# A change to a kernel

A Trainium2 kernel in Tile. Each change is traced through the code before it is run; then its result is given, and at the end why.

## The inputs

From the reference program:

~~~python
D_MODEL = 2048
BATCH = 1
SEQ = 256
DEPTH = 1
DEC_BATCH = 1
DEC_SEQ = 32
PAST_LEN = 128
CHUNK = 64
N_HEADS = 16
QK_NOPE = 128
QK_ROPE = 64
V_HEAD = 128
Q_LORA = 512
KV_LORA = 512
POOL_WINDOWS = (2, 4, 8, 16)
POOL_GROUPS = len(POOL_WINDOWS)
POOL_WIDTH = D_MODEL // 2
POOL_GC = POOL_WIDTH // POOL_GROUPS
POOL_HIST = max(POOL_WINDOWS) - 1
D_FF = 5632
N_BRANCH = 2
D_IN = POOL_WIDTH + Q_LORA + KV_LORA + QK_ROPE + N_BRANCH * D_MODEL
ROPE_THETA = 10000.0
EPS = 1e-6
Q_BLOCK = 128
SM_SCALE = (QK_NOPE + QK_ROPE) ** -0.5
NEG_INF = -1e30
kernel_name = 'hybrid_pool_mla_macaron_stream_step'
_first_inputs = setup_inputs
_narrow_inputs = setup_inputs
~~~

The reference program's inputs, by name, type and shape:

~~~text
x_prompt: float32 [1, 256, 2048]
x_sample: float32 [1, 32, 2048]
cache_ckv: float32 [1, 1, 128, 512]
cache_krope: float32 [1, 1, 128, 64]
state_pool: float32 [1, 1, 15, 1024]
g_ffn1: float32 [1, 2048]
w1_gate: float32 [1, 2048, 5632]
w1_up: float32 [1, 2048, 5632]
w1_down: float32 [1, 5632, 2048]
g_mix: float32 [1, 2048]
w_in: float32 [1, 2048, 6208]
g_q_lat: float32 [1, 512]
g_kv_lat: float32 [1, 512]
w_uq: float32 [1, 512, 16, 192]
w_uk: float32 [1, 512, 16, 128]
w_uv: float32 [1, 512, 16, 128]
w_o_attn: float32 [1, 2048, 2048]
w_pool: float32 [1, 4, 256, 256]
pool_scale: float32 [1, 1024]
w_pool_out: float32 [1, 1024, 2048]
w_out: float32 [1, 2048, 2048]
g_ffn2: float32 [1, 2048]
w2_gate: float32 [1, 2048, 5632]
w2_up: float32 [1, 2048, 5632]
w2_down: float32 [1, 5632, 2048]
g_final: float32 [2048]
~~~

## The kernel

This version passes the check below.

~~~python
from contextlib import ExitStack
import concourse.bass as bass
import concourse.tile as tile
from concourse import mybir
from concourse.masks import make_identity
from concourse._compat import with_exitstack
F32 = mybir.dt.float32
F32R = mybir.dt.float32r
AF = mybir.ActivationFunctionType
ALU = mybir.AluOpType
AX = mybir.AxisListType
P = 128
D = 2048
KD = D // P
SEQ = 256
DEC = 32
T = SEQ + DEC
PAST = 128
S = T + PAST
FF = 5632
KF = FF // P
HEADS = 16
NOPE = 128
ROPE = 64
LAT = 512
KL = LAT // P
WINDOWS = (2, 4, 8, 16)
HIST = 15
EPS = 1e-6
SCALE = (NOPE + ROPE) ** -0.5
CHUNKS = ((0, 11), (11, 22), (22, 33), (33, 44))
TB = T // 3
T_BUFS = 78
RAW_BUFS = 5
SPLIT_BUFS = 4
LOAD_AHEAD = 5
SPLIT_AHEAD = 2
PIECE = 512
WARM = 7
@with_exitstack
def kernel_body(ctx: ExitStack, tc: tile.TileContext, i, o):
    nc = tc.nc
    pe, dve, act, pool, sp = nc.tensor, nc.vector, nc.scalar, nc.gpsimd, nc.sync
    cst = ctx.enter_context(tc.tile_pool(name="cst", bufs=1))
    tp = ctx.enter_context(tc.tile_pool(name="tp", bufs=T_BUFS))
    wraw = ctx.enter_context(tc.tile_pool(name="wraw", bufs=RAW_BUFS))
    wsp = ctx.enter_context(tc.tile_pool(name="wsp", bufs=SPLIT_BUFS))
    sm = ctx.enter_context(tc.tile_pool(name="sm", bufs=4))
    b2 = ctx.enter_context(tc.tile_pool(name="b2", bufs=2))
    b3 = ctx.enter_context(tc.tile_pool(name="b3", bufs=3))
    b4 = ctx.enter_context(tc.tile_pool(name="b4", bufs=4))
    psa = ctx.enter_context(tc.tile_pool(name="psa", bufs=8, space=bass.MemoryType.PSUM))
    hspill = tc.dram_tile([KD, P, T], F32, name="hspill")
    def col(name, dt=F32):
        return tp.tile([P, T], dt, tag="t", name=name)
    def acc():
        return psa.tile([P, 512], F32, tag="acc", name="acc")
    def f(ap):
        return ap.bitcast(F32)
    steps = []
    due = []
    now = [0]
    queued = []
    piece = [None]
    packed = set()
    def step(fn, src=None, n=0, load=None, split=None):
        if src is not None and load is None and queued:
            load = queued.pop(0)
        steps.append((src, n, fn, load, split, piece[0]))
    def later(lag, fn):
        due.append((now[0] + lag, fn))
    def run():
        weighted = [k for k, s in enumerate(steps) if s[0] is not None]
        raws, splits = {}, {}
        at = [0, 0, 0]
        def load_to(n):
            while at[0] < min(n, len(weighted)):
                k = weighted[at[0]]
                src, m, _, extra, _, _ = steps[k]
                if extra is not None:
                    extra()
                raw = wraw.tile([P, 1024], F32, tag="raw", name="raw")
                sp.dma_start(out=raw[:, :m], in_=src)
                raws[k] = raw
                at[0] += 1
        def split_some(n, count):
            while at[1] < min(n, len(weighted)) and count:
                k = weighted[at[1]]
                m, extra = steps[k][1], steps[k][4]
                if k not in splits:
                    if extra is not None:
                        extra()
                    splits[k] = (wsp.tile([P, 1024], F32R, tag="whi", name="whi"),
                                 wsp.tile([P, 1024], F32R, tag="wlo", name="wlo"))
                    at[2] = 0
                c = slice(at[2], m if steps[k][5] is None else min(m, at[2] + steps[k][5]))
                if k in packed:
                    hi, raw = (w[:, c].rearrange("p (j c) -> p j c", c=P) for w in (splits[k][0], raws[k]))
                    split_into(hi[:, :, :64], hi[:, :, 64:], raw[:, :, :64])
                else:
                    split_into(splits[k][0][:, c], splits[k][1][:, c], raws[k][:, c])
                at[2] = c.stop
                count -= 1
                if c.stop == m:
                    raws.pop(k)
                    at[1] += 1
        done = 0
        load_to(LOAD_AHEAD)
        start()
        for k, (src, n, fn, _, _, late) in enumerate(steps):
            now[0] = k
            load_to(done + 1 + LOAD_AHEAD)
            split_some(done + 1, 99)
            if late is None:
                split_some(done + 1 + SPLIT_AHEAD, 99)
            if src is not None:
                fn(*splits.pop(k))
                done += 1
            else:
                fn()
            ready = [d for d in due if d[0] <= k]
            due[:] = [d for d in due if d[0] > k]
            for _, g in ready:
                g()
            if late is not None:
                split_some(done + SPLIT_AHEAD, 1 if src is None else 2)
        while due:
            ready = list(due)
            due.clear()
            for _, g in ready:
                g()
    def mac(out, hi, lo, wcol, xh, xl, first, last):
        c = slice(wcol, wcol + P)
        pe.matmul(out, hi[:, c], xh, start=first, stop=False)
        pe.matmul(out, hi[:, c], xl, start=False, stop=False)
        pe.matmul(out, lo[:, c], xh, start=False, stop=last)
    def linear(blocks, xs, post, lag=1, n=T):
        st = {}
        nk = sum(b[2] for b in blocks)
        def body(k0, kn, hi, lo):
            if "ps" not in st:
                st["ps"] = acc()
                st["n"] = 0
            xh, xl = xs()
            for j in range(kn):
                mac(st["ps"][:, :n], hi, lo, j * P, xh[k0 + j], xl[k0 + j], st["n"] == 0, st["n"] == nk - 1)
                st["n"] += 1
            if st["n"] == nk:
                later(lag, lambda: post(st["ps"]))
        for src, k0, kn in blocks:
            step(lambda hi, lo, k0=k0, kn=kn: body(k0, kn, hi, lo), src, kn * P)
    def halves(w, m):
        return [(w[m, 0], 0, 8), (w[m, 1], 8, 8)]
    def split_act(src, scale_col, name):
        hi, lo = col(name + "h", F32R), col(name + "l", F32R)
        act.activation(hi, src, AF.Copy, scale=scale_col)
        dve.scalar_tensor_tensor(out=lo, in0=src, scalar=scale_col, in1=f(hi), op0=ALU.mult, op1=ALU.subtract)
        return hi, lo
    def split_into(hi, lo, src):
        act.copy(hi, src)
        dve.tensor_tensor(out=lo, in0=src, in1=f(hi), op=ALU.subtract)
    def split_dve(src, name):
        hi, lo = col(name + "h", F32R), col(name + "l", F32R)
        dve.tensor_copy(hi, src)
        dve.tensor_tensor(out=lo, in0=src, in1=f(hi), op=ALU.subtract)
        return hi, lo
    def square_into(st, src, apart=False):
        sq = col("sq")
        act.activation(sq, src, AF.Square)
        if "ss" not in st:
            st["ss"] = [sq]
        elif apart:
            st["ss"].append(sq)
        else:
            dve.tensor_tensor(out=st["ss"][0], in0=st["ss"][0], in1=sq, op=ALU.add)
    def keep_warm(n):
        ps = acc()
        for _ in range(n):
            pe.matmul(ps[:, :P], ones, ones, start=True, stop=True)
    def norm_part(st, x, first, last):
        if first:
            st["sum"] = acc()
        for j in range(3):
            pe.matmul(st["sum"][:TB, j : j + 1], x[:, j * TB : (j + 1) * TB], ones[:, 0:1],
                      start=first and j == 0, stop=last and j == 2)
    def norm_sum(st, width):
        for n in range(st.get("done", 0), len(st["ss"])):
            norm_part(st, st["ss"][n], n == 0, n == len(st["ss"]) - 1)
        ps = st["sum"]
        v = sm.tile([TB, 3], F32, tag="v", name="v")
        dve.tensor_scalar(v, ps[:TB, 0:3], 1.0 / width, EPS, op0=ALU.mult, op1=ALU.add)
        r = sm.tile([TB, 3], F32, tag="r3", name="r3")
        pool.tensor_tensor(out=r, in0=v, in1=mhalf, op=ALU.pow)
        st["r3"] = r
    def norm_spread(st, scale=1.0, copy=True):
        ps = acc()
        for j in range(3):
            pe.matmul(ps[:, j * TB : (j + 1) * TB], st["r3"][:, j : j + 1].to_broadcast([TB, P]), ident[:TB, :TB],
                      start=True, stop=True)
        if copy:
            st["r"] = col("r")
            act.activation(st["r"], ps[:, :T], AF.Copy, scale=scale)
        else:
            st["r"] = ps[:, :T]
    def rope_rows(hd):
        return slice(64 * (hd % 2), 64 * (hd % 2) + 64)
    ident = cst.tile([P, P], F32, name="ident")
    ones = cst.tile([P, P], F32, name="ones")
    mhalf = cst.tile([TB, 3], F32, name="mhalf")
    prompt_p = [[cst.tile([P, (b + 1) * P], F32, name=f"p{q}{b}") for b in range(2)] for q in range(2)]
    gains = {n: cst.tile([P, w], F32, name=n) for n, w in
             (("g1", KD), ("gm", KD), ("g2", KD), ("gf", KD), ("gq", KL), ("gkv", KL), ("psc", 8))}
    cosT = cst.tile([P, T], F32, name="cosT")
    sinT = cst.tile([P, T], F32, name="sinT")
    inv16 = cst.tile([P, 4, 16], F32, name="inv16")
    hist = cst.tile([P, 8, HIST], F32, name="hist")
    krz = [cst.tile([P, S], F32, name=f"krz{j}") for j in range(2)]
    krh = cst.tile([P, SEQ], F32R, name="krh")
    krl = [cst.tile([P, SEQ], F32R, name=f"krl{j}") for j in range(2)]
    ckvh = cst.tile([P, KL, S], F32R, name="ckvh")
    ckvl = cst.tile([P, KL, S], F32R, name="ckvl")
    ckvn = cst.tile([P, KL, P], F32R, name="ckvn")
    pfar = cst.tile([P, P], F32, name="pfar")
    pnew = cst.tile([P, P], F32, name="pnew")
    osam = cst.tile([P, P], F32, name="osam")
    h = {}
    x1, x2, x3 = ({}, {}), ({}, {}), ({}, {})
    n1, n2, n3, n4, nkv, nq = {}, {}, {}, {}, {}, {}
    def enter(k, src, gain, xs, st):
        xs[0][k], xs[1][k] = split_act(src, gain[:, k : k + 1], "x")
        square_into(st, src)
    def ffn(wg, wu, wd, xs, st, last, together=None):
        extra = [lambda: norm_sum(st, D), lambda: norm_spread(st)]
        for c, (f0, f1) in enumerate(CHUNKS):
            mid = ({}, {})
            sv = {}
            def post_g(ps, m, sv=sv):
                z = col("z")
                dve.tensor_tensor(out=z, in0=ps[:, :T], in1=st["r"], op=ALU.mult)
                sv[m] = col("s")
                act.activation(sv[m], z, AF.Silu)
            def post_u(ps, m, sv=sv, mid=mid):
                u = col("u")
                dve.tensor_tensor(out=u, in0=ps[:, :T], in1=st["r"], op=ALU.mult)
                g = col("g")
                dve.tensor_tensor(out=g, in0=u, in1=sv.pop(m), op=ALU.mult)
                mid[0][m], mid[1][m] = split_dve(g, "m")
            if together is not None and c == 0:
                f0 += 2
                together(post_g, post_u)
            for m in range(f0, f1):
                for w, post in ((wg, post_g), (wu, post_u)):
                    first = bool(extra)
                    linear(halves(w, m), lambda: xs, lambda ps, m=m, post=post: post(ps, m),
                           lag=1 if not first else 4 if w is wg else 2)
                    if first:
                        step(extra.pop(0))
            f0 = CHUNKS[c][0]
            for m in range(KD):
                blocks = []
                k = f0
                while k < f1:
                    n = min(6, f1 - k)
                    blocks.append((wd[m, :, k * P : (k + n) * P], k, n))
                    k += n
                def post_d(ps, m=m, fin=(c == len(CHUNKS) - 1)):
                    dve.scalar_tensor_tensor(out=h[m], in0=ps[:, :T], scalar=0.5, in1=h[m], op0=ALU.mult, op1=ALU.add)
                    if fin:
                        last(m)
                linear(blocks, lambda mid=mid: mid, post_d)
    def start():
        dve.memset(ones, 1.0)
        act.copy(pfar, ones)
        keep_warm(WARM)
        make_identity(nc, ident)
        dve.memset(mhalf, -0.5)
        for p in prompt_p:
            for b in range(2):
                dve.memset(p[b][0:64, b * P + 64 :], 0.0)
        for j in range(2):
            other = slice(64 - 64 * j, 128 - 64 * j)
            pool.memset(krz[j][other], 0.0)
            pool.memset(f(krl[j][other]), 0.0)
        pool.memset(pnew[64:], 0.0)
    def load_gains():
        for n in ("gm", "g2", "gf", "gq", "gkv", "psc"):
            sp.dma_start(out=gains[n], in_=i[n])
    def first_tiles(post_g, post_u):
        ps = []
        def load_x(k):
            if k == 0:
                act.dma_start(out=gains["g1"], in_=i["g1"])
            h[k] = col("h")
            sp.dma_start(out=h[k], in_=i["x"][:, k, :])
        def split_x(k):
            x1[0][k], x1[1][k] = split_act(h[k], gains["g1"][:, k : k + 1], "x")
        def body(k, hi, lo):
            if k == 0:
                ps.extend(acc() for _ in range(4))
            for j in range(4):
                mac(ps[j][:, :T], hi, lo, j * P, x1[0][k], x1[1][k], k == 0, k == KD - 1)
            square_into(n1, h[k])
            if k == KD - 1:
                for j, post in enumerate((post_g, post_g, post_u, post_u)):
                    later(6, lambda j=j, post=post: post(ps[j], j % 2))
        for k in range(KD):
            step(lambda hi, lo, k=k: body(k, hi, lo), i["ws"][k], 512, lambda k=k: load_x(k), lambda k=k: split_x(k))
        queued.append(load_gains)
        for t, n in ((cosT, "cos"), (sinT, "sin"), (inv16, "inv16"), (hist, "hist")):
            queued.append(lambda t=t, n=n: sp.dma_start(out=t, in_=i[n]))
        queued.append(lambda: [sp.dma_start(out=krz[j][rope_rows(j), T:], in_=i["krpast"][rope_rows(j)]) for j in range(2)])
    def to_mix(m):
        enter(m, h[m], gains["gm"], x2, n2)
        pool.dma_start(out=hspill[m], in_=h[m])
        del h[m]
    ffn(i["wg1"], i["wu1"], i["wd1"], x1, n1, to_mix, together=first_tiles)
    pooled = ({}, {})
    def past_latents():
        act.activation(ckvn[:, :, 2 * DEC :], ones[:, : 2 * DEC].unsqueeze(1).to_broadcast([P, KL, 2 * DEC]), AF.Copy, scale=0.0)
        for k in range(KL):
            c = b4.tile([P, PAST], F32, tag="kn", name="past")
            sp.dma_start(out=c, in_=i["ckvpast"][:, k, :])
            act.copy(ckvh[:, k, T:], c)
            dve.tensor_tensor(out=ckvl[:, k, T:], in0=c, in1=f(ckvh[:, k, T:]), op=ALU.subtract)
    def post_z(ps, j):
        g, w = j // 2, WINDOWS[j // 2]
        z = b4.tile([P, SEQ + DEC + 2 * HIST], F32, tag="kn", name="z")
        pool.memset(z[:, 0:HIST], 0.0)
        pool.tensor_copy(z[:, HIST + SEQ : 2 * HIST + SEQ], hist[:, j, :])
        parts = ((HIST, 0, SEQ), (2 * HIST + SEQ, SEQ, DEC))
        for a, t0, n in parts:
            dve.tensor_tensor(out=z[:, a : a + n], in0=ps[:, t0 : t0 + n], in1=n2["r"][:, t0 : t0 + n], op=ALU.mult)
        width = SEQ + DEC + 2 * HIST
        cur, k = z, 1
        while k < w:
            nxt = b3.tile([P, width], F32, tag="vs", name="win")
            lo = 2 * k - 1
            pool.tensor_tensor(out=nxt[:, lo:], in0=cur[:, lo:], in1=cur[:, lo - k : width - k], op=ALU.add)
            cur, k = nxt, 2 * k
        pool.dma_start(out=o["pool"][:, j, 0, :], in_=z[:, SEQ : SEQ + HIST])
        pool.dma_start(out=o["pool"][:, j, 1, :], in_=z[:, width - HIST :])
        def finish():
            pd = col("pd")
            dve.tensor_tensor(out=pd[:, 0:16], in0=cur[:, HIST : HIST + 16], in1=inv16[:, g, :], op=ALU.mult)
            dve.tensor_tensor(out=pd[:, 0:16], in0=pd[:, 0:16], in1=z[:, HIST : HIST + 16], op=ALU.subtract)
            for a, t0, n in ((HIST + 16, 16, SEQ - 16), parts[1]):
                dve.scalar_tensor_tensor(out=pd[:, t0 : t0 + n], in0=cur[:, a : a + n], scalar=1.0 / w,
                                         in1=z[:, a : a + n], op0=ALU.mult, op1=ALU.subtract)
            pooled[0][j], pooled[1][j] = split_dve(pd, "pl")
        later(3, finish)
    x2s = lambda: x2
    for j in range(8):
        linear(halves(i["wz"], j), x2s, lambda ps, j=j: post_z(ps, j), lag=4 if j == 0 else 2 if j == 1 else 1)
        if j == 0:
            step(lambda: norm_sum(n2, D))
        if j == 1:
            step(lambda: norm_spread(n2))
    vkv, vq, ckvf = {}, {}, {}
    qlat = ({}, {})
    def post_kv(ps, k):
        vkv[k] = col("vkv")
        dve.tensor_tensor(out=vkv[k], in0=ps[:, :T], in1=n2["r"], op=ALU.mult)
        square_into(nkv, vkv[k])
    def post_q(ps, k):
        v = col("vq")
        dve.tensor_tensor(out=v, in0=ps[:, :T], in1=n2["r"], op=ALU.mult)
        square_into(nq, v)
        qlat[0][k], qlat[1][k] = split_act(v, gains["gq"][:, k : k + 1], "ql")
    def rope(ps, cs, out):
        sw = col("sw")
        for q in range(4):
            a, b = 32 * q, 32 * (q ^ 1)
            act.copy(sw[a : a + 32], ps[b : b + 32, :T])
        dve.tensor_tensor(out=out, in0=ps[:, :T], in1=cs[0], op=ALU.mult)
        dve.tensor_tensor(out=sw, in0=sw, in1=cs[1], op=ALU.mult)
        dve.tensor_tensor(out=out, in0=out, in1=sw, op=ALU.add)
    def angles(r):
        cs = (col("cr"), col("sr"))
        pool.tensor_tensor(out=cs[0], in0=cosT, in1=r, op=ALU.mult)
        pool.tensor_tensor(out=cs[1], in0=sinT, in1=r, op=ALU.mult)
        return cs
    def half_linear(blocks, xs, post):
        ps = []
        def body(k0, kn, hi):
            if not ps:
                ps.append(acc())
            xh, xl = xs()
            for j in range(kn):
                for n, x in enumerate((xh, xl)):
                    pe.matmul(ps[0][:, :T], hi[:, j * P : j * P + P], x[k0 + j], start=k0 + j + n == 0,
                              stop=k0 + j == KD - 1 and n == 1)
            if k0 + kn == KD:
                later(1, lambda: post(ps[0]))
        for src, k0, kn in blocks:
            packed.add(len(steps))
            step(lambda hi, lo, k0=k0, kn=kn: body(k0, kn, hi), src, kn * P)
    def post_kr(ps):
        k, v, s = col("krn"), col("krv"), col("krs")
        for a, b in ((0, 64), (64, 0)):
            act.copy(s[a : a + 64], ps[b : b + 64, :T])
        dve.tensor_tensor(out=v, in0=ps[:, :T], in1=s, op=ALU.add)
        rope(v, angles(n2["r"]), k)
        pool.dma_start(out=o["krope"], in_=k[0:64])
        act.copy(krh, k[:, :SEQ])
        for j in range(2):
            rows = rope_rows(j)
            act.copy(krz[j][rows, :T], k[rows])
            dve.tensor_tensor(out=krl[j][rows], in0=k[rows, :SEQ], in1=f(krh[rows]), op=ALU.subtract)
    def make_ckv(k):
        c = col("ckvf")
        dve.scalar_tensor_tensor(out=c, in0=vkv[k], scalar=gains["gkv"][:, k : k + 1], in1=nkv["r"],
                                 op0=ALU.mult, op1=ALU.mult)
        split_into(ckvh[:, k, :T], ckvl[:, k, :T], c)
        pool.dma_start(out=o["ckv"][:, k, :], in_=c)
        act.copy(ckvn[:, k, 0:DEC], f(ckvh[:, k, SEQ:T]))
        act.copy(ckvn[:, k, DEC : 2 * DEC], f(ckvl[:, k, SEQ:T]))
    half_linear(halves(i["wkr"], 0), x2s, post_kr)
    for k in range(KL):
        linear(halves(i["wkv"], k), x2s, lambda ps, k=k: post_kv(ps, k))
    step(past_latents)
    for k in range(KL):
        linear(halves(i["wq"], k), x2s, lambda ps, k=k: post_q(ps, k))
        if k == 1:
            step(lambda: norm_sum(nkv, LAT))
        if k == 2:
            step(lambda: (norm_spread(nkv), [later(3 * k + 2, lambda k=k: make_ckv(k)) for k in range(KL)]))
    mixed = ({}, {})
    def pool_mix(gg, hi, lo):
        prev = None
        for g2 in range(2):
            for mt in range(2):
                ps = acc()
                j = 4 * gg + 2 * g2 + mt
                for kt in range(2):
                    kk = 4 * gg + 2 * g2 + kt
                    mac(ps[:, :T], hi, lo, ((g2 * 2 + mt) * 2 + kt) * P, pooled[0][kk], pooled[1][kk], kt == 0, kt == 1)
                if prev:
                    mix_out(*prev)
                prev = (ps, j)
        later(1, lambda: mix_out(*prev))
    def mix_out(ps, j):
        mixed[0][j], mixed[1][j] = split_act(ps[:, :T], gains["psc"][:, j : j + 1], "mx")
    ga, sb, gate = {}, {}, {}
    qcs = []
    def post_gate(ps, to, m):
        z = col("zg")
        dve.tensor_tensor(out=z, in0=ps[:, :T], in1=n2["r"], op=ALU.mult)
        to[m] = col("sg")
        act.activation(to[m], z, AF.Sigmoid)
    def post_a(ps, m):
        ga[m] = col("ga")
        dve.tensor_tensor(out=ga[m], in0=ps[:, :T], in1=gate.pop(m), op=ALU.mult)
    for m in range(KD):
        linear(halves(i["wga"], m), x2s, lambda ps, m=m: post_gate(ps, gate, m))
        if m < 2:
            step(lambda hi, lo, m=m: pool_mix(m, hi, lo), i["wpool"][m], 1024)
            continue
        if m == 2:
            step(lambda: norm_sum(nq, LAT))
        for k in range(3) if m == 2 else (m,):
            linear([(i["wpo"][k], 0, 8)], lambda: mixed, lambda ps, k=k: post_a(ps, k))
            if m == 2 and k == 1:
                step(lambda: norm_spread(nq, SCALE))
            if m == 2 and k == 2:
                step(lambda: qcs.append(angles(nq["r"])))
    for m in range(KD):
        linear(halves(i["wgb"], m), x2s, lambda ps, m=m: post_gate(ps, sb, m))
    qn, qr, kn, vt, vs = {}, {}, {}, {}, {}
    qns, qrs, kns, pr, pts = {}, {}, {}, {}, {}
    oh = ({}, {})
    def q_rope(pair, hi, lo):
        ps = acc()
        for kt in range(KL):
            mac(ps[:, :T], hi, lo, kt * P, qlat[0][kt], qlat[1][kt], kt == 0, kt == KL - 1)
        def post():
            qr[pair] = col("qr")
            rope(ps, qcs[0], qr[pair])
            def split():
                qrs[pair] = b2.tile([P, 2, P], F32R, tag="qrs", name="qrs")
                for j, (a, b) in enumerate(((0, 64), (64, 0))):
                    split_into(qrs[pair][a : a + 64, j, :], qrs[pair][b : b + 64, j, :], qr[pair][a : a + 64, P:SEQ])
            later(1, split)
        later(1, post)
    def q_nope(pair, j, hi, lo):
        ps = acc()
        for kt in range(KL):
            mac(ps[:, :T], hi, lo, (j * KL + kt) * P, qlat[0][kt], qlat[1][kt], kt == 0, kt == KL - 1)
        def post():
            hd = 2 * pair + j
            qn[hd] = col("qn")
            dve.tensor_tensor(out=qn[hd], in0=ps[:, :T], in1=nq["r"], op=ALU.mult)
            def split():
                qns[hd] = b4.tile([P, 2, P], F32R, tag="qns", name="qns")
                split_into(qns[hd][:, 0, :], qns[hd][:, 1, :], qn[hd][:, P:SEQ])
            later(1, split)
        later(1, post)
    def k_nope(pair, j, hi, lo):
        ps = acc()
        for kt in range(KL):
            mac(ps[:, :S], hi, lo, (j * KL + kt) * P, ckvh[:, kt, :], ckvl[:, kt, :], kt == 0, kt == KL - 1)
        def post():
            hd = 2 * pair + j
            kn[hd] = b4.tile([P, S], F32, tag="kn", name="kn")
            act.copy(kn[hd], ps[:, :S])
            kns[hd] = b2.tile([P, 2, SEQ], F32R, tag="kns", name="kns")
            split_into(kns[hd][:, 0, :], kns[hd][:, 1, :], ps[:, :SEQ])
        later(1, post)
    def values(pair, s, hi, lo):
        if pair not in vt:
            vt[pair] = b2.tile([P, 2, 2 * P], F32, tag="v", name="v")
            vs[pair] = b3.tile([P, 2, 2 * P], F32, tag="vs", name="vs")
        ps = acc()
        for kt in range(KL):
            c = slice(kt * 256, (kt + 1) * 256)
            first, last = kt == 0, kt == KL - 1
            if s == 3:
                a = ckvn[:, kt, :]
                pe.matmul(ps[:, :256], a, hi[:, c], start=first, stop=False)
                pe.matmul(ps[:, :256], a, lo[:, c], start=False, stop=last)
            else:
                r0 = T if s == 2 else s * P
                a, b = ckvh[:, kt, r0 : r0 + P], ckvl[:, kt, r0 : r0 + P]
                pe.matmul(ps[:, :256], a, hi[:, c], start=first, stop=False)
                pe.matmul(ps[:, :256], b, hi[:, c], start=False, stop=False)
                pe.matmul(ps[:, :256], a, lo[:, c], start=False, stop=last)
        if s == 3:
            act.copy(vs[pair][:, 1, :], ps[:, :256])
        elif s == 2:
            dve.tensor_copy(vs[pair][:, 0, :], ps[:, :256])
        elif s:
            dve.tensor_copy(vt[pair][:, 1, :], ps[:, :256])
        else:
            act.copy(vt[pair][:, 0, :], ps[:, :256])
    def softmax(parts):
        n = len(parts)
        nb = sm.tile([P, 2], F32, tag="nb", name="nb")
        su = sm.tile([P, 2], F32, tag="su", name="su")
        rs = sm.tile([P, 2], F32, tag="rs", name="rs")
        seen = []
        for b, (p, s, low, high) in enumerate(parts):
            rows = ((0, P, low),) if low == high else ((0, 64, low), (64, P, high))
            seen += [(p[r0:r1, :nk], s[r0:r1, :nk], nb[r0:r1, b : b + 1], su[r0:r1, b : b + 1]) for r0, r1, nk in rows]
        for _, s, m, _ in seen:
            dve.tensor_reduce(out=m, in_=s, axis=AX.X, op=ALU.max, negate=True)
        for p, s, m, t in seen:
            act.activation(p, s, AF.Exp, bias=m, accum_out=t)
        def divide():
            dve.reciprocal(rs[:, :n], su[:, :n])
            for b, (p, _, _, _) in enumerate(parts):
                dve.tensor_scalar_mul(out=p, in0=p, scalar1=rs[:, b : b + 1])
        later(1, divide)
    def scores(hd):
        outs = (acc()[:, :P], acc()[:, : 2 * P])
        pe.matmul(outs[0], qn[hd][:, :P], kn[hd][:, :P], start=True, stop=False)
        pe.matmul(outs[0], qr[hd // 2][:, :P], krz[hd % 2][:, :P], start=False, stop=True)
        q, k, r = qns.pop(hd), kns.pop(hd), qrs[hd // 2]
        pe.matmul(outs[1], q[:, 0, :], k[:, 0, :], start=True, stop=False)
        pe.matmul(outs[1], q[:, 0, :], k[:, 1, :], start=False, stop=False)
        pe.matmul(outs[1], q[:, 1, :], k[:, 0, :], start=False, stop=False)
        pe.matmul(outs[1], r[:, hd % 2, :], krh, start=False, stop=False)
        pe.matmul(outs[1], r[:, hd % 2, :], krl[hd % 2], start=False, stop=True)
        p = prompt_p[hd % 2]
        softmax([(p[b], outs[b], b * P + 64, b * P + P) for b in range(2)])
        pr[hd] = p
    def transposes(hd):
        p0, p1 = pr.pop(hd)
        pt = acc()
        pe.transpose(out=pt[:, 0:P], in_=p0, identity=ident)
        pe.transpose(out=pt[:, P : 2 * P], in_=p1[:, 0:P], identity=ident)
        pe.transpose(out=pt[:, 2 * P : 3 * P], in_=p1[:, P:], identity=ident)
        pts[hd] = b2.tile([P, 3 * P], F32, tag="pts", name="pts")
        act.copy(pts[hd], pt[:, : 3 * P])
    def attend(hd):
        v = vt[hd // 2]
        c = slice((hd % 2) * P, (hd % 2) * P + P)
        pt = pts.pop(hd)
        ops = acc()
        pe.matmul(ops[:, 0:SEQ], v[:, 0, c], pt[:, :SEQ], start=True, stop=False)
        pe.matmul(ops[:, P:SEQ], v[:, 1, c], pt[:, SEQ:], start=False, stop=True)
        hi, lo = col("oh", F32R), col("ol", F32R)
        oh[0][hd], oh[1][hd] = hi, lo
        act.copy(hi[:, :SEQ], ops[:, :SEQ])
        dve.tensor_tensor(out=lo[:, :SEQ], in0=ops[:, :SEQ], in1=f(hi[:, :SEQ]), op=ALU.subtract)
    def quad(n):
        return [(slice(32 * j, 32 * j + 32), 4 * n + j) for j in range(4)]
    def scores4(n):
        ps = acc()
        out = ps[:, : S - SEQ]
        for r, hd in quad(n):
            pe.matmul(out[r], qn[hd][:, SEQ:T], kn[hd][:, SEQ:], start=True, stop=False)
        for r, hd in quad(n):
            pe.matmul(out[r], qr[hd // 2][:, SEQ:T], krz[hd % 2][:, SEQ:], start=False, stop=True)
        pr["new"] = b2.tile([P, S - SEQ], F32, tag="s", name="s")
        softmax([(pr["new"], out, S - SEQ, S - SEQ)])
    def transposes4():
        p = pr.pop("new")
        pt = acc()
        pe.transpose(out=pt[:, 0:P], in_=p[:, DEC:], identity=ident)
        pe.transpose(out=pt[0:DEC, P : 2 * P], in_=p[:, :DEC], identity=ident)
        act.copy(pfar, pt[:, 0:P])
        for a in (0, DEC):
            act.copy(pnew[a : a + DEC], pt[0:DEC, P : 2 * P])
    def attend4(n):
        ps = acc()
        for r, hd in quad(n):
            c = slice((hd % 2) * P, (hd % 2) * P + P)
            pe.matmul(ps[r, :P], pfar[:, r], vs[hd // 2][:, 0, c], start=True, stop=False)
        for r, hd in quad(n):
            c = slice((hd % 2) * P, (hd % 2) * P + P)
            pe.matmul(ps[r, :P], pnew[:, r], vs[hd // 2][:, 1, c], start=False, stop=True)
        act.copy(osam, ps[:, :P])
    def spread4(n):
        ps = acc()
        pe.transpose(out=ps[:, :P], in_=osam, identity=ident)
        for r, hd in quad(n):
            hi, lo = oh[0][hd][:, SEQ:T], oh[1][hd][:, SEQ:T]
            act.copy(hi, ps[:, r])
            dve.tensor_tensor(out=lo, in0=ps[:, r], in1=f(hi), op=ALU.subtract)
    NP = HEADS // 2
    held = {}
    units = {"r": q_rope, "k": k_nope, "q": q_nope, "v": values}
    sources = {"r": ("wuqr", 512), "k": ("wuk", 1024), "q": ("wuqn", 1024), "v": ("wuv", 1024)}
    def proj(pair, *parts):
        for what, *rest in parts:
            def body(*w, what=what, rest=rest):
                if w:
                    held[what] = w
                units[what](pair, *rest, *held[what])
            n, width = sources[what]
            if rest and rest[0]:
                step(body)
            else:
                step(body, i[n][pair], width)
    mg = ({}, {})
    bps = {}
    def post_b(ps, m):
        t = col("tb")
        dve.tensor_tensor(out=t, in0=ps[:, :T], in1=sb.pop(m), op=ALU.mult)
        dve.tensor_tensor(out=t, in0=t, in1=ga.pop(m), op=ALU.add)
        mg[0][m], mg[1][m] = split_dve(t, "mg")
    def wo_part(m, half, q):
        def body(*w):
            if w:
                held[m, half] = w
            if half == q == 0:
                bps[m] = acc()
            for j in range(4 * q, 4 * q + 4):
                k = 8 * half + j
                mac(bps[m][:, :T], *held[m, half], j * P, oh[0][k], oh[1][k], k == 0, k == 15)
            if half == q == 1:
                later(1, lambda: post_b(bps.pop(m), m))
        if q:
            step(body)
        else:
            step(body, i["wo"][m, half], 1024)
    def wo_parts(*parts):
        for m, half, q in parts:
            wo_part(m, half, q)
    AHEAD = (((("r",), ("q", 0)), (("q", 1), ("v", 0), ("v", 1))),
             ((("k", 0), ("k", 1)), (("v", 2), ("v", 3))))
    FILL = ((((0, 0, 0),), ((0, 0, 1),)), (((1, 0, 0), (1, 0, 1)), ((2, 0, 0), (2, 0, 1))))
    def fill(hd, n):
        if hd // 2 + 1 < NP:
            proj(hd // 2 + 1, *AHEAD[hd % 2][n])
        else:
            wo_parts(*FILL[hd % 2][n])
    piece[0] = PIECE
    proj(0, ("r",), ("q", 0), ("q", 1), ("k", 0), ("k", 1), ("v", 0), ("v", 1), ("v", 2), ("v", 3))
    for hd in range(HEADS + 1):
        old, four = hd - 1, hd and hd % 4 == 0
        if hd:
            step(lambda old=old: transposes(old))
        if four:
            step(transposes4)
        if hd < HEADS:
            step(lambda hd=hd: scores(hd))
            if hd % 4 == 3:
                step(lambda hd=hd: scores4(hd // 4))
            fill(hd, 0)
            if hd > 4 and hd % 4 == 1:
                step(lambda hd=hd: spread4(hd // 4 - 1))
        else:
            wo_parts((3, 0, 0), (3, 0, 1))
        if hd:
            step(lambda old=old: attend(old))
        if four:
            step(lambda old=old: attend4(old // 4))
        if hd < HEADS:
            fill(hd, 1)
        else:
            wo_parts((0, 1, 0))
            step(lambda old=old: spread4(old // 4))
    wo_parts((1, 1, 0), (0, 1, 1), (1, 1, 1))
    piece[0] = None
    hre = {}
    def reload(m):
        hre[m] = col("hre")
        sp.dma_start(out=hre[m], in_=hspill[m])
    for m in range(KD):
        wo_parts(*((m, half, q) for half in range(m < 4, 2 if m > 1 else 0) for q in range(2)))
        if m >= 8:
            step(lambda m=m: [reload(2 * (m - 8)), reload(2 * (m - 8) + 1)])
    def post_out(ps, m):
        h[m] = hre[m]
        dve.tensor_tensor(out=h[m], in0=ps[:, :T], in1=h[m], op=ALU.add)
        enter(m, h[m], gains["g2"], x3, n3)
    for m in range(KD):
        linear(halves(i["wout"], m), lambda: mg, lambda ps, m=m: post_out(ps, m))
    def to_end(m):
        square_into(n4, h[m], apart=m == KD - 1)
        if m == KD - 2:
            norm_part(n4, n4["ss"][0], True, False)
            n4["done"] = 1
        act.activation(h[m], h[m], AF.Copy, scale=gains["gf"][:, m : m + 1])
    ffn(i["wg2"], i["wu2"], i["wd2"], x3, n3, to_end)
    def finish():
        keep_warm(4)
        norm_sum(n4, D)
        keep_warm(4)
        norm_spread(n4, copy=False)
        m = 0
        for k, n in enumerate((1, 1, 2, 2, 3, 3, 3, 1)):
            y = wraw.tile([P, 1024], F32, tag="raw", name="y")
            for q in range(n):
                dve.tensor_tensor(out=y[:, q * T : (q + 1) * T], in0=h[m + q], in1=n4["r"], op=ALU.mult)
            (act if k % 2 else sp).dma_start(out=o["y"][:, m : m + n, :], in_=y[:, : n * T])
            m += n
    step(lambda: None)
    step(lambda: None)
    step(finish)
    with tc.manual_schedule():
        run()
def _blocks(w):
    k, m = w.shape
    return w.reshape(k // 1024, 8, 128, m // 128, 128).transpose(3, 0, 2, 1, 4).reshape(m // 128, k // 1024, 128, 1024)
def _rows(w):
    k, m = w.shape
    return w.reshape(k // 128, 128, m // 128, 128).transpose(2, 1, 0, 3).reshape(m // 128, 128, k)
def _cols(g):
    return g.reshape(-1, 128).T
def _layout(np, a):
    a = {k: np.asarray(v) for k, v in a.items()}
    x = np.concatenate([a["x_prompt"][0], a["x_sample"][0]], axis=0)
    out = {"x": x.T.reshape(KD, 128, T).transpose(1, 0, 2)}
    for n in (1, 2):
        out[f"wg{n}"] = _blocks(a[f"w{n}_gate"][0])
        out[f"wu{n}"] = _blocks(a[f"w{n}_up"][0])
        out[f"wd{n}"] = _rows(a[f"w{n}_down"][0])
    out["ws"] = np.concatenate([a["w1_gate"][0][:, :256], a["w1_up"][0][:, :256]], axis=1).reshape(KD, 128, 512)
    w = a["w_in"][0]
    out["wz"] = _blocks(w[:, 0:1024])
    out["wq"] = _blocks(w[:, 1024:1536])
    out["wkv"] = _blocks(w[:, 1536:2048])
    kr = w[:, 2048:2112]
    out["wkr"] = _blocks(np.concatenate([kr, kr], axis=1))
    out["wga"] = _blocks(w[:, 2112:4160])
    out["wgb"] = _blocks(w[:, 4160:6208])
    def pairs(u):
        return u.reshape(4, 128, 8, 2, 128).transpose(2, 1, 3, 0, 4).reshape(8, 128, 1024)
    uq = a["w_uq"][0]
    out["wuqn"] = pairs(uq[:, :, :NOPE])
    out["wuqr"] = uq[:, :, NOPE:].reshape(4, 128, 8, 128).transpose(2, 1, 0, 3).reshape(8, 128, 512)
    out["wuk"] = pairs(a["w_uk"][0])
    out["wuv"] = a["w_uv"][0].reshape(4, 128, 8, 256).transpose(2, 1, 0, 3).reshape(8, 128, 1024)
    out["wpool"] = a["w_pool"][0].reshape(2, 2, 2, 128, 2, 128).transpose(0, 3, 1, 4, 2, 5).reshape(2, 128, 1024)
    out["wpo"] = _rows(a["w_pool_out"][0])
    out["wo"] = _blocks(a["w_o_attn"][0])
    out["wout"] = _blocks(a["w_out"][0])
    for n, g in (("g1", "g_ffn1"), ("gm", "g_mix"), ("g2", "g_ffn2"), ("gq", "g_q_lat"), ("gkv", "g_kv_lat"),
                 ("psc", "pool_scale")):
        out[n] = _cols(a[g][0])
    out["gf"] = _cols(a["g_final"])
    out["hist"] = a["state_pool"][0, 0].T.reshape(8, 128, HIST).transpose(1, 0, 2)
    out["ckvpast"] = a["cache_ckv"][0, 0].T.reshape(KL, 128, PAST).transpose(1, 0, 2)
    out["krpast"] = np.tile(a["cache_krope"][0, 0].T, (2, 1))
    half = ROPE // 2
    inv = np.float32(10000.0) ** (-np.arange(half, dtype=np.float32) * np.float32(2.0) / np.float32(ROPE))
    pos = np.concatenate([np.arange(SEQ), PAST + np.arange(DEC)]).astype(np.float32)
    ang = (pos[:, None] * inv[None, :]).T
    out["cos"] = np.tile(np.cos(ang), (4, 1))
    out["sin"] = np.tile(np.concatenate([-np.sin(ang), np.sin(ang)]), (2, 1))
    cnt = np.minimum(np.arange(16)[None, :] + 1, np.array(WINDOWS)[:, None]).astype(np.float32)
    out["inv16"] = np.broadcast_to(np.float32(1.0) / cnt, (128, 4, 16))
    return {k: np.ascontiguousarray(v, dtype=np.float32) for k, v in out.items()}
_OUTS = {"y": (128, KD, T), "ckv": (128, KL, T), "krope": (64, T), "pool": (128, 8, 2, HIST)}
def kernel(**inputs):
    import numpy as np
    import concourse.bacc as bacc
    from concourse.bass_utils import run_bass_kernel_spmd
    nc = bacc.Bacc("TRN2", target_bir_lowering=False, num_devices=1)
    arrays = _layout(np, inputs)
    i = {n: nc.dram_tensor(f"in_{n}", a.shape, F32, kind="ExternalInput").ap() for n, a in arrays.items()}
    o = {n: nc.dram_tensor(f"out_{n}", s, F32, kind="ExternalOutput").ap() for n, s in _OUTS.items()}
    with tile.TileContext(nc) as tc:
        kernel_body(tc, i, o)
    r = run_bass_kernel_spmd(nc, [{f"in_{n}": a for n, a in arrays.items()}], core_ids=[0]).results[0]
    def rows(name, width):
        v = r[f"out_{name}"]
        return v.transpose(2, 1, 0).reshape(T, width)
    y, ckv, kr = rows("y", D), rows("ckv", LAT), r["out_krope"].T
    pl = r["out_pool"].transpose(2, 3, 1, 0).reshape(2, HIST, 1024)
    return (
        y[None, :SEQ], y[None, SEQ:],
        ckv[None, None, :SEQ], kr[None, None, :SEQ], pl[None, 0:1],
        ckv[None, None, SEQ:], kr[None, None, SEQ:], pl[None, 1:2],
    )
~~~

## The check

Each version is built for the chip and then run in the instruction-level simulator with its race detector on. The run must end, and the outputs must be finite and agree with the reference within bounds. A version can fail by a data race, a semaphore race, a deadlock, NaN or inf, wrong values, a read of memory that it has not written, or a refusal by the build. The simulator fills memory that was never written with NaN and refuses most reads of bytes that still belong to an earlier tile. Tile gives a tile its slot at its first write; tiles of one tag take their slots in the order in which the code first writes them, while other ready work may be reordered; a deadlock over slots is found when the kernel is built.

## Change 1, to the kernel above

~~~diff
--- before.py
+++ after.py
@@ -30,7 +30,7 @@
 SCALE = (NOPE + ROPE) ** -0.5
 CHUNKS = ((0, 11), (11, 22), (22, 33), (33, 44))
 TB = T // 3
-T_BUFS = 78
+T_BUFS = 72
 RAW_BUFS = 5
 SPLIT_BUFS = 4
 LOAD_AHEAD = 5
~~~

### Trace

1. The diff has one hunk: `T_BUFS = 78` becomes `72`. The only user is `tp = ... bufs=T_BUFS`, whose single tag "t" serves every `col()` tile `[P, T]`. No shape, PSUM bank, index, engine or explicit semaphore is altered. SBUF use falls by 6 x 288 x 4 = 6912 bytes per partition, so space closes at once.

2. Question: does any point need more than 72 live "t" tiles? First, the early FFN. In chunks 0 to 2, `h` holds 16, `x1` holds 32, `n1["r"]` 1, and the first ten `mid` pairs 20: 69 in all. At the eleventh `post_u`, `s`, `u` and `g` make 72; after the product `s` and `u` die, and `g` with the two tiles of `split_dve` again makes 72. That fits exactly. In the last chunk `x1` is dead after its last up projection, so `to_mix` stays well lower.

3. Latent section: `x2` 32, `n2["r"]` 1, `pooled` up to 16, `vkv` 4, `qlat` 8, norm and rope temporaries a few more. That is in the sixties, and closes.

4. The `wga` loop comes next. After m=2 these stay live: `x2` 32, since `wgb` later reads all of it; `n2["r"]` 1, read by every `post_gate`; `qlat` 8, read by the later `q_rope` and `q_nope`; `nq["r"]` 1 and the two tiles of `angles(nq["r"])`, read in attention; and `mixed` 16 (eight hi and eight lo), read by each `wpo` step through m=15. The base is 32+1+8+3+16 = 60. `pooled` died at `pool_mix`; `vkv` and the `nkv` tiles died with `make_ckv`.

5. Every trip adds a `ga[m]` that lives until `post_b`. Order per trip: two `wga` steps, one `wpo` step after which `post_gate(m)` fires, then the next first `wga` step after which `post_a(m)` fires. For m=3, `post_gate` sees 60 + 3 + `zg` + `sg` = 65. For m=10, `post_gate` has 72, and `post_a(10)` has 60 + 10 + gate + new `ga` = 72. Both fit.

6. For m=11: 60 + 11 `ga`, then `z = col("zg")` is number 72. `act.activation(to[m], z, AF.Sigmoid)` must write `sg`, number 73, while reading `z`; `z` cannot be released before that activation finishes. In the old version the worst trip, m=15, needs 60+15+2 = 77, within 78, so the count agrees with the passing constant.

7. Could a later instruction on another engine free a slot? The base tiles that die soonest are `mixed`, after the `wpo` matmuls of m=15, and nothing of `x2` dies before `wgb`. The matmuls need split weights, and `split_into` starts with `act.copy(hi, src)`, queued on ScalarE behind the blocked Sigmoid. `SPLIT_AHEAD = 2` gives at most three weighted steps already split, reaching about `wpo` of m=12. The release sits three trips beyond that. ScalarE waits for a slot, TensorE waits for ScalarE's weights, and the release waits for TensorE: a cycle.

8. Could reordering break it? `with tc.manual_schedule(): run()` issues the steps as written, and the first writes of tag "t" keep code order. `zg` depends on nothing that could delay it usefully, and one tile too many is live in any such order.

9. Remaining places, briefly. The output projection: `oh` 32 plus `ga`, `sb` and `mg` together 32 make 64, and reloads add two per trip; after the m=11 reload it is 72, so `tb` in `post_b(11)` would be number 73, with `oh` not released until the m=15 steps. In `wout`, `mg` 32 + `h` 16 + 22 of `x3` + `ss` = 71 at `post_out(11)`; hi makes 72 and lo 73, with `mg` released only in the trip of m=15. Each is a further block of the same kind.

10. Weighing: no value, bank or race is altered ahead of this, since a pool waits for releases instead of overwriting. The slot cycle at `post_gate` for m=11 is met first, is certain from the counts, and is of the sort found at build. The forecast is a deadlock.

Verdict before the run: it deadlocks (chance of passing: 3 in 100).

### Result

The version deadlocked.

~~~text
DeadlockException: Deadlock detected!
Tile sg_12037 (needed by I-12038, InstActivation from kernel.py::449) is waiting for a slot of tag 't' of pool 'tp' (bufs=72); all of that tag's slots are held by cr_11159, ga_11112, ga_11126, ga_11163, ga_11286, ga_11384, ga_11482, ga_11580, ga_11678, ga_11776, ga_11874, ga_11972, mxh_10807, mxh_10818, mxh_10829, mxh_10875, mxh_10929, mxh_10940, mxh_10951, mxh_10997, mxl_10808, mxl_10819, mxl_10830, mxl_10876, mxl_10930, mxl_10941, mxl_10952, mxl_10998, qlh_10522, qlh_10575, qlh_10651, qlh_10753, qll_10523, qll_10576, qll_10652, qll_10754, r_11124, r_9547, sr_11160, xh_8600, xh_8654, xh_8709, [cut]
Tile raw_12102 (needed by I-12103, InstDMACopy from kernel.py::83) is waiting for a slot of tag 'raw' (without tag= or offset=, a tile's tag is its name) of pool 'wraw' (bufs=5); all of that tag's slots are held by raw_11941, raw_11974, raw_12004, raw_12039, raw_12072.
If the tiles on a line above must be live at the same time, raise bufs= for their tag or give some of them another tag.
  line 794, in kernel: with tile.TileContext(nc) as tc:
~~~

## Why change 1 failed

Another version passed the same check. Against the failing version:

~~~diff
--- before.py
+++ after.py
@@ -30,7 +30,7 @@
 SCALE = (NOPE + ROPE) ** -0.5
 CHUNKS = ((0, 11), (11, 22), (22, 33), (33, 44))
 TB = T // 3
-T_BUFS = 72
+T_BUFS = 78
 RAW_BUFS = 5
 SPLIT_BUFS = 4
 LOAD_AHEAD = 5
@@ -80,7 +80,7 @@
                 if extra is not None:
                     extra()
                 raw = wraw.tile([P, 1024], F32, tag="raw", name="raw")
-                sp.dma_start(out=raw[:, :m], in_=src)
+                (act if at[0] < 2 else sp).dma_start(out=raw[:, :m], in_=src)
                 raws[k] = raw
                 at[0] += 1
         def split_some(n, count):
@@ -288,17 +288,32 @@
     def first_tiles(post_g, post_u):
         ps = []
         def load_x(k):
-            if k == 0:
-                act.dma_start(out=gains["g1"], in_=i["g1"])
             h[k] = col("h")
             sp.dma_start(out=h[k], in_=i["x"][:, k, :])
+            if k == 0:
+                sp.dma_start(out=gains["g1"], in_=i["g1"])
         def split_x(k):
-            x1[0][k], x1[1][k] = split_act(h[k], gains["g1"][:, k : k + 1], "x")
+            g = gains["g1"][:, k : k + 1]
+            if k:
+                x1[0][k], x1[1][k] = split_act(h[k], g, "x")
+                return
+            hi, lo = x1[0][k], x1[1][k] = col("xh", F32R), col("xl", F32R)
+            dve.tensor_scalar_mul(out=hi, in0=h[k], scalar1=g)
+            dve.scalar_tensor_tensor(out=lo, in0=h[k], scalar=g, in1=f(hi), op0=ALU.mult, op1=ALU.subtract)
         def body(k, hi, lo):
             if k == 0:
                 ps.extend(acc() for _ in range(4))
-            for j in range(4):
-                mac(ps[j][:, :T], hi, lo, j * P, x1[0][k], x1[1][k], k == 0, k == KD - 1)
+            c = [slice(j * P, j * P + P) for j in range(4)]
+            xh, xl = x1[0][k], x1[1][k]
+            if k < 2:
+                for j in range(4):
+                    pe.matmul(ps[j][:, :T], hi[:, c[j]], xh, start=k == 0, stop=False)
+                    pe.matmul(ps[j][:, :T], hi[:, c[j]], xl, start=False, stop=False)
+                for j in range(4):
+                    pe.matmul(ps[j][:, :T], lo[:, c[j]], xh, start=False, stop=False)
+            else:
+                for j in range(4):
+                    mac(ps[j][:, :T], hi, lo, j * P, xh, xl, False, k == KD - 1)
             square_into(n1, h[k])
             if k == KD - 1:
                 for j, post in enumerate((post_g, post_g, post_u, post_u)):
~~~

The message stops at `sg_12037`, the output of `act.activation(to[m], z, AF.Sigmoid)` in `post_gate`, with all 72 slots of tag 't' held. The printed names match the code's live set. `x2` holds 32 tiles, all read again in the `wgb` loop. The two `r` tiles, `cr` and `sr` add 4, `qlh`/`qll` 8 and `mxh`/`mxl` 16, which makes 60. The list shows eleven `ga`, so `post_a` has run through m=10 and the gate is that of m=11. Sixty plus 11 plus its `zg` is 72; `zg` is in the cut part, likely, since the Sigmoid reads it. `sg` would be the 73rd tile.

The next release in code order is `mixed`, read until the `wpo` step of m=15. Those matmuls need weights whose `act.copy(hi, src)` is issued after the Sigmoid. The line on `raw_12102` is likely a consequence: the five raw tiles wait for their own splits, whose `act.copy` also stands behind the Sigmoid.

The rule is the message's: a tile waits until a slot of its tag is free. Only `T_BUFS = 78` removes the fault. This loop needs at most 60 + 14 + 2 = 76, at `post_gate` for m=14, because the `wpo` step of m=15, the last to read `mixed`, is written before the `post_gate` of m=15. So the wait no longer arises; that is a cure, not a silencing.

On a chip. The build stops while the instructions are being ordered, so no program exists and nothing reaches a chip.

The trace in hindsight. The forecast was right, by the true cause; step 6 decided it, and the eleven printed `ga` confirm its count.

Two steps have a false detail. Step 6 calls m=15 the worst trip, with 77 tiles; that counts `mixed` after its last read, and the worst is m=14 with 76, still within 78. Step 7 says the three split steps reach "about `wpo` of m=12". The loop calls `split_some(done + 1 + SPLIT_AHEAD, 99)` at the current step, so the three are `wpo` of m=11 itself and the two `wga` halves of m=12. The cycle stands.

Step 8 leans on `tc.manual_schedule()`, whose code is not printed. Step 9's two later blocks, at `post_b(11)` and `post_out(11)`, recount correctly, but no run shows them: not run. The passing version, with 78 slots, gets through both places. Step 9 misses a place: in the `wgb` loop, 16 `ga` and 44 other tiles stay live, so `post_gate` for m=11 would need 60 + 11 + 2 = 73 before `x2` begins to die at m=15; this too was not run. The result settles step 7's doubt about an early release.

To carry over. When a shared tag's `bufs` is lowered, count the tiles live at each first write across whole loops, and check whether the next release depends on work queued behind the waiting write.
